# A change to a kernel

A Trainium2 kernel in Tile for eight cores. Each change is traced through the code before it is run; then its result is given, and at the end why.

## The inputs

From the reference program:

~~~python
D_MODEL = 1024
BATCH = 1
SEQ = 1024
DEPTH = 1
N_MIXERS = 2
N_HYENA_LAYERS = (DEPTH + N_MIXERS - 1) // N_MIXERS
N_NA_LAYERS = DEPTH // N_MIXERS
GRID_W = 64
RMS_EPS = 1e-6
HY_SHORT_CONV = 3
HY_EMB_DIM = 33
HY_N_BANDS = (HY_EMB_DIM - 1) // 2
HY_FILTER_WIDTH = 64
HY_FAST_DECAY_PCT = 0.3
HY_SLOW_DECAY_PCT = 1.5
HY_DECAY_TARGET = 1e-2
NA_HEADS = 16
NA_HEAD_DIM = D_MODEL // NA_HEADS
NA_KH = 8
NA_KW = 16
FFN_HIDDEN = -(-8 * D_MODEL // (3 * 256)) * 256
kernel_name = "hybrid_hyena_natten_encoder"
_drawn_inputs = setup_float32
def setup_float32(seed: int = 0) -> dict:
    key = jax.random.key(0)
    ks = iter(jax.random.split(key, 40))
    nrm = lambda shape, scale: scale * jax.random.normal(next(ks), shape, jnp.float32)
    D, F, NH, NN = D_MODEL, FFN_HIDDEN, N_HYENA_LAYERS, N_NA_LAYERS
    base_decay = jnp.abs(jnp.linspace(math.log(HY_DECAY_TARGET) / HY_SLOW_DECAY_PCT,
                                      math.log(HY_DECAY_TARGET) / HY_FAST_DECAY_PCT, D, dtype=jnp.float32))
    return {
        "x": nrm((BATCH, SEQ, D), 1.0),
        "norm_mix": 1.0 + nrm((DEPTH, D), 0.02),
        "norm_ffn": 1.0 + nrm((DEPTH, D), 0.02),
        "norm_final": 1.0 + nrm((D,), 0.02),
        "hy_w_in": nrm((NH, D, 3 * D), D ** -0.5),
        "hy_b_in": nrm((NH, 3 * D), 0.02),
        "hy_conv_w": nrm((NH, HY_SHORT_CONV, 3 * D), HY_SHORT_CONV ** -0.5),
        "hy_conv_b": nrm((NH, 3 * D), 0.02),
        "hy_f_w1": nrm((NH, HY_EMB_DIM, HY_FILTER_WIDTH), HY_EMB_DIM ** -0.5),
        "hy_f_b1": nrm((NH, HY_FILTER_WIDTH), 0.02),
        "hy_f_w2": nrm((NH, HY_FILTER_WIDTH, HY_FILTER_WIDTH), HY_FILTER_WIDTH ** -0.5),
        "hy_f_b2": nrm((NH, HY_FILTER_WIDTH), 0.02),
        "hy_f_w3": nrm((NH, HY_FILTER_WIDTH, HY_FILTER_WIDTH), HY_FILTER_WIDTH ** -0.5),
        "hy_f_b3": nrm((NH, HY_FILTER_WIDTH), 0.02),
        "hy_f_freq": 1.0 + nrm((NH, HY_FILTER_WIDTH), 0.02),
        "hy_f_wout": nrm((NH, HY_FILTER_WIDTH, 2 * D), HY_FILTER_WIDTH ** -0.5),
        "hy_decay": base_decay * (1.0 + nrm((NH, 2, D), 0.05)),
        "hy_skip": nrm((NH, D), 0.5),
        "hy_w_out": nrm((NH, D, D), D ** -0.5),
        "hy_b_out": nrm((NH, D), 0.02),
        "na_w_qkv": nrm((NN, D, 3 * D), D ** -0.5),
        "na_b_qkv": nrm((NN, 3 * D), 0.02),
        "na_rpb": nrm((NN, NA_HEADS, 2 * NA_KH - 1, 2 * NA_KW - 1), 0.02),
        "na_w_o": nrm((NN, D, D), D ** -0.5),
        "na_b_o": nrm((NN, D), 0.02),
        "ffn_w_gate": nrm((DEPTH, D, F), D ** -0.5),
        "ffn_w_up": nrm((DEPTH, D, F), D ** -0.5),
        "ffn_w_down": nrm((DEPTH, F, D), F ** -0.5),
    }
def setup_float32(seed=0):
    import zlib
    import numpy as np
    out = dict(_drawn_inputs(seed))
    spreads = {}
    factors = {'norm_mix': 3.148,
     'norm_ffn': 12.898,
     'norm_final': 8.961,
     'hy_b_in': 3.52,
     'hy_conv_b': 3.364,
     'hy_f_b1': 8.0,
     'hy_f_b2': 8.0,
     'hy_f_b3': 8.0,
     'hy_f_freq': 8.0,
     'hy_decay': 3.354,
     'hy_b_out': 22.552}
    for name, (base, spread) in spreads.items():
        noise = np.random.default_rng([zlib.crc32(name.encode()), seed]).standard_normal(out[name].shape)
        drawn = base * np.exp(spread * noise) if base else spread * noise
        out[name] = __import__('jax').numpy.asarray(drawn.astype(out[name].dtype))
    for name, factor in factors.items():
        out[name] = (out[name] * factor).astype(out[name].dtype)
    return out
def setup_inputs():
    return {k: jnp.asarray(v).astype(jnp.bfloat16) for k, v in setup_float32(0).items()}
~~~

## The kernel

This version passes the check below.

~~~python
import numpy as np
import ml_dtypes
from concourse import mybir
import concourse.bass as bass
from concourse.replica_groups import get_cc_xor_peer_info
BF = mybir.dt.bfloat16
F32 = mybir.dt.float32
ACT = mybir.ActivationFunctionType
ALU = mybir.AluOpType
EPS = 1e-6
ALL = [list(range(8))]
TWO_PI = 6.283185
MAGIC = 12582912.0
C8 = ("core_a", "core_b", "hbm")
NF = 4
SETS = ((0, 64), (64, 128))
def input_shard_spec():
    return {
        "hy_decay": (None, None, C8),
        "hy_skip": (None, C8),
        "ffn_w_gate": (None, None, "hbm"),
        "ffn_w_up": (None, None, "hbm"),
        "ffn_w_down": (None, "hbm", None),
    }
def _consts():
    bf = ml_dtypes.bfloat16
    n = np.arange(512)[:, None].astype(np.float64)
    j = np.arange(512)[None, :].astype(np.float64)
    th = np.pi * (2 * n + 1) * (4 * j + 1) / 4096.0
    mp = np.cos(th) + np.sin(th)
    mm = np.cos(th) - np.sin(th)
    perm = np.concatenate([np.arange(0, 512, 2), np.arange(1, 512, 2)])
    th1 = np.pi * (perm[:, None] + 1.0) * (4 * j + 1) / 2048.0
    cc, ss = np.cos(th1), np.sin(th1)
    def chunk(m):
        return m.reshape(4, 128, 512).transpose(1, 0, 2)
    fwd = np.stack([chunk(mp), chunk(mm)], axis=1)
    filt = np.stack([chunk(cc), chunk(ss)], axis=1)
    inv = np.stack([chunk(mp.T), chunk(mm.T)], axis=1)
    pos = np.concatenate([perm + 1, 1023 - perm])
    pos[1023] = 0
    L = 1024
    t = np.linspace(0.0, 1.0, L, dtype=np.float32).astype(np.float64)
    w = 2.0 * np.pi * np.arange(L) / L
    bands = np.linspace(1e-4, 15, 16)
    feat = np.concatenate([t[:, None], np.cos(bands[None] * w[:, None]), -np.sin(bands[None] * w[:, None])], axis=1)
    feat = feat[pos].T
    c0 = np.zeros((128, 592), np.float32)
    c0[0:33, 0:512] = feat[:, 0:512]
    c0[64:97, 0:512] = feat[:, 512:1024]
    c16 = c0[:, 512:528]
    c16[:, 0:8] = -t[pos].reshape(8, 128).T
    p = np.arange(128)
    c16[:, 8] = np.where(p % 2 == 0, 1.0, -1.0)
    c16[:, 9] = -c16[:, 8]
    c16[:, 10] = -0.5
    c0[:, 528:592] = np.eye(128).astype(bf).view(np.float32)
    return dict(
        fwd=np.ascontiguousarray(fwd).astype(bf),
        filt=np.ascontiguousarray(filt).astype(bf),
        inv=np.ascontiguousarray(inv).astype(bf),
        c0=c0,
    )
def kernel(tc, ins, outs):
    nc = tc.nc
    K = _consts()
    dr = {k: nc.inline_tensor(v, name="cst_" + k) for k, v in K.items()}
    out = outs[0]
    class Ordered:
        def __init__(self, eng):
            self.eng = eng
        def __getattr__(self, name):
            f = getattr(self.eng, name)
            return lambda *a, **k: tc.keep_in_program_order(f(*a, **k))
    vec, act, pool, pe = Ordered(nc.vector), Ordered(nc.scalar), Ordered(nc.gpsimd), Ordered(nc.tensor)
    sb = tc.alloc_tile_pool(name="sb", bufs=1)
    tmp = tc.alloc_tile_pool(name="tmp", bufs=2)
    psA = tc.alloc_tile_pool(name="psA", bufs=4, space=bass.MemoryType.PSUM)
    psB = tc.alloc_tile_pool(name="psB", bufs=4, space=bass.MemoryType.PSUM)
    turn = [0]
    def bank(name, shape=(128, 512), dt=F32, pool=None):
        if pool is None:
            turn[0] += 1
            pool = (psA, psB)[turn[0] % 2]
        return pool.tile(list(shape), dt, tag="b", name=name)
    def bankB(name, shape=(128, 512), dt=F32):
        return bank(name, shape, dt, psB)
    share = {
        "y1": "hh", "x1T": "hh", "xr": "ha", "h2X": "E", "aT": "win", "prr": "sq0", "prs": "sq1", "PQ": "muk", "GR": "hm01",
        "x2T": "hm01", "of": "muk", "x2g": "R1", "sq3": "R2", "x1g": "v", "sqT": "sq2", "sq3t": "s", "sq4": "v", "sq5": "x0g", "sq6": "R1", "sq7": "R2",
        "wd0": "filt", "wd1": "fwd", "oall0": "xT0", "oall1": "xT1",
    }
    def T(shape, dt, name):
        return sb.tile(list(shape), dt, name=name, tag=share.get(name, name))
    def after(inst, *deps):
        for d in deps:
            tc.add_manual_dep(inst.ins, d.ins.name, mybir.DependencyInfo(mybir.DependencyClass.Sync, mybir.DependencyReason.DATA), reason="hold")
    def load(out_, in_, *deps):
        d = nc.sync.dma_start(out=out_, in_=in_)
        tc.keep_in_program_order(d)
        after(d, *deps)
        return d
    mm, tr = pe.matmul, pe.transpose
    act.preload_act_table(ACT.Exp)
    dec = T([128, 2, 128], BF, "dec")
    act.dma_start(out=dec[:], in_=ins["hy_decay"][0:1].broadcast_to([128, 2, 128]))
    c16 = T([128, 16], F32, "c16")
    act.dma_start(out=c16[:], in_=dr["c0"][:, 512:528])
    c0 = T([128, 592], F32, "c0")
    act.dma_start(out=c0[:], in_=dr["c0"][:, :])
    w1d = T([112, 64], BF, "w1d")
    vec.memset(w1d[:], 0.0)
    for h in range(2):
        act.dma_start(out=w1d[64 * h:64 * h + 33, :], in_=ins["hy_f_w1"][0])
    rowsM = T([4, 128], BF, "rowsM")
    rowsG = T([8, 128], BF, "rowsG")
    load(rowsG[:], ins["norm_mix"].rearrange("o (c p) -> (o c) p", p=128))
    load(rowsM[3:4, :].rearrange("p (h c) -> p h c", h=2), ins["hy_f_b3"][0:1, :].unsqueeze(1).broadcast_to([1, 2, 64]))
    pid = nc.sync.partition_id()
    ch = bass.ds(pid * 128, 128)
    win = T([128, 8, 3, 128], BF, "win")
    wv = ins["hy_w_in"][0].rearrange("(k p) (g c) -> p k g c", p=128, g=3)
    xT = [T([128, 4, 1024], BF, "xT%d" % i) for i in range(2)]
    xv = ins["x"][0]
    xc = lambda c: xT[c // 4][:, c % 4, :]
    def loadx(i):
        tc.keep_in_program_order(nc.sync.dma_start_transpose(out=xT[i // 2][:, 2 * (i % 2):2 * (i % 2) + 2, :], in_=xv[:, 256 * i:256 * i + 256]))
    load(win[:, :, 2, :], wv[:, :, 2, ch])
    loadx(0)
    loadx(1)
    load(win[:, :, 1, :], wv[:, :, 1, ch])
    loadx(2)
    loadx(3)
    load(win[:, :, 0, :], wv[:, :, 0, ch])
    feat = c0[0:112, 0:512]
    ident = c0[:, 528:592].bitcast(BF)
    sgE = c16[:, 8:9]
    sgO = c16[:, 9:10]
    neg_half = c16[:, 10:11]
    w2d = T([128, 64], BF, "w2d")
    w3d = T([128, 64], BF, "w3d")
    rowsB = T([16, 128], BF, "rowsB")
    rowsL = T([24, 128], BF, "rowsL")
    wout2 = T([128, 2, 128], BF, "wout2")
    warm = T([128, 512], BF, "warm")
    vec.memset(warm[:], 1.0)
    def busy(n):
        pb = bank("pb")
        for _ in range(n):
            mm(pb[:], lhsT=warm[:, 0:128], rhs=warm[:], start=True, stop=True)
    def rowm(i, k):
        pool.dma_start(out=rowsM[i:i + 1, :].rearrange("p (h c) -> p h c", h=2), in_=ins[k][0:1, :].unsqueeze(1).broadcast_to([1, 2, 64]))
    for i, k in enumerate(("hy_f_freq", "hy_f_b1", "hy_f_b2")):
        rowm(i, k)
    for wd_, k in ((w2d, "hy_f_w2"), (w3d, "hy_f_w3")):
        for h in range(2):
            pool.dma_start(out=wd_[64 * h:64 * h + 64, :], in_=ins[k][0])
    mask2 = T([128, 128], BF, "mask2")
    vec.memset(mask2[:], 0.0)
    vec.memset(mask2[0:64, 0:64], 1.0)
    vec.memset(mask2[64:128, 64:128], 1.0)
    ones = T([128, 1], BF, "ones")
    vec.memset(ones[:], 1.0)
    zero8 = T([128, 8], BF, "zero8")
    vec.memset(zero8[:], 0.0)
    busy(9)
    dabs = T([128, 256], F32, "dabs")
    dec2 = dec[:].rearrange("p a b -> p (a b)")
    vec.scalar_tensor_tensor(out=dabs[:], in0=dec2, scalar=-1.0, in1=dec2, op0=ALU.mult, op1=ALU.max)
    E = T([128, 8, 256], BF, "E")
    for c in range(8):
        act.activation(out=E[:, c], in_=dabs[:], func=ACT.Exp, scale=c16[:, c:c + 1])
    act.preload_act_table(ACT.Silu)
    sq = [T([128, 1024], BF, "sq3t" if c == 3 else "sq%d" % c) for c in range(8)]
    def square(c):
        if c in (6,):
            vec.tensor_tensor(out=sq[c][:], in0=xc(c), in1=xc(c), op=ALU.mult)
        elif c in (1,):
            pool.tensor_tensor(out=sq[c][:], in0=xc(c), in1=xc(c), op=ALU.mult)
        else:
            act.activation(out=sq[c][:], in_=xc(c), func=ACT.Square)
    filt = T([128, 2, 4, 512], BF, "filt")
    load(filt[:], dr["filt"][:, :, :, :])
    load(rowsL[0:8, :], ins["norm_ffn"].rearrange("o (c p) -> (o c) p", p=128))
    load(rowsL[8:16, :], ins["norm_final"].rearrange("(c p) -> c p", p=128))
    load(rowsL[16:24, :], ins["hy_b_out"].rearrange("o (c p) -> (o c) p", p=128))
    xO = T([128, 8, 128], BF, "xO")
    for i in range(2):
        load(xO[:, 4 * i:4 * i + 4, :], xT[i][:, :, ch])
    fwd = T([128, 2, 4, 512], BF, "fwd")
    load(fwd[:], dr["fwd"][:, :, :, :])
    inv = T([128, 2, 4, 512], BF, "inv")
    load(inv[:], dr["inv"][:, :, :, :])
    wo = T([128, 8, 1024], BF, "wo")
    wov = ins["hy_w_out"][0].rearrange("(k p) d -> p k d", p=128)
    for i in range(2):
        load(wo[:, 4 * i:4 * i + 4], wov[:, 4 * i:4 * i + 4])
    wgv = ins["ffn_w_gate"][0].rearrange("(k p) f -> p k f", p=128)
    wuv = ins["ffn_w_up"][0].rearrange("(k p) f -> p k f", p=128)
    wdv = ins["ffn_w_down"][0].rearrange("(k p) d -> p k d", p=128)
    gu = []
    def load_gu(q, *deps):
        f0, f1 = 256 * q, min(256 * q + 256, 1408)
        t = T([128, 2, 8, f1 - f0], BF, "gu%d" % q)
        load(t[:, 0], wgv[:, :, f0:f1], *deps)
        load(t[:, 1], wuv[:, :, f0:f1], *deps)
        gu.append(t)
    load_gu(0)
    load_gu(1)
    load_gu(2)
    prM = bankB("prM", (128, 4), BF)
    tr(prM[:], rowsM[:], ident[0:4, 0:4])
    colsM = T([128, 4], F32, "colsM")
    vec.tensor_copy(out=colsM[:], in_=prM[:])
    s1 = T([128, 1], F32, "s1")
    vec.tensor_scalar(out=s1[:], in0=colsM[:, 0:1], scalar1=1.0 / (2 * np.pi), scalar2=None, op0=ALU.mult)
    s2 = T([128, 3], F32, "s2")
    vec.tensor_scalar(out=s2[:], in0=colsM[:, 1:4], scalar1=s1[:], scalar2=None, op0=ALU.mult)
    wf = []
    def wfold(w, p):
        t = T([p, 2, 64], F32, "wf%d" % len(wf))
        vec.tensor_tensor(out=t[:], in0=w[:].unsqueeze(1).broadcast_to([p, 2, 64]), in1=mask2[0:p].rearrange("p (a b) -> p a b", a=2), op=ALU.mult)
        wf.append(t)
    muk = T([128, 2, 512], F32, "muk")
    hm01 = T([128, 2, 512], F32, "hm01")
    h3 = T([128, 512], BF, "h3")
    hin = lambda l, c: feat[:, c] if l == 0 else hm01[:, l - 1, c]
    pm = {}
    def mlp_mm(l):
        for i in range(2):
            c = slice(256 * i, 256 * i + 256)
            pm[i] = bankB("pm%d%d" % (l, i), (128, 256))
            mm(pm[i][:], lhsT=wf[l][:].rearrange("p a b -> p (a b)"), rhs=hin(l, c), start=True, stop=True)
    def mlp_act(l):
        for i in range(2):
            c = slice(256 * i, 256 * i + 256)
            u, k = muk[:, 0, c], muk[:, 1, c]
            vec.tensor_scalar(out=u, in0=pm[i][:], scalar1=s1[:], scalar2=s2[:, l:l + 1], op0=ALU.mult, op1=ALU.add)
            vec.tensor_scalar(out=k, in0=u, scalar1=MAGIC, scalar2=MAGIC, op0=ALU.add, op1=ALU.subtract)
            vec.tensor_tensor(out=u, in0=u, in1=k, op=ALU.subtract)
            act.activation(out=hm01[:, l, c] if l < 2 else h3[:, c], in_=u, func=ACT.Sin, scale=TWO_PI)
    pz = {}
    def inproj(g, c0_, c1_):
        for hf in range(2):
            if c0_ == 0:
                pz[g, hf] = bank("pz%d%d" % (g, hf), pool=psA if g else psB)
            for c in range(c0_, c1_):
                mm(pz[g, hf][:], lhsT=win[:, c, g, :], rhs=xc(c)[:, 512 * hf:512 * hf + 512], start=(c == 0), stop=(c == 7))
    g1c = T([128, 8], BF, "g1c")
    def gain(g, eng, a, b):
        eng.tensor_tensor(out=win[:, a:b, g, :], in0=win[:, a:b, g, :], in1=g1c[:, a:b].unsqueeze(2).broadcast_to([128, b - a, 128]), op=ALU.mult)
    ms1 = T([128, 2, 8], F32, "ms1")
    def stats(i):
        pst = bankB("pst%d" % i, (128, 8))
        mm(pst[:], lhsT=warm[:, 0:128], rhs=zero8[:], start=True, stop=False)
        for c in range(4 * i, 4 * i + 4):
            for b in range(8):
                mm(pst[:, b:b + 1], lhsT=sq[c][:, 128 * b:128 * b + 128], rhs=ones[:], start=False, stop=(c == 4 * i + 3 and b == 7))
        return pst
    def evict_z(g, z):
        for hf in range(2):
            vec.tensor_tensor(out=z[:, 1 + 512 * hf:513 + 512 * hf], in0=pz[g, hf][:], in1=rbc1[:, 512 * hf:512 * hf + 512], op=ALU.mult)
    def conv(g, z):
        pc = []
        for hf in range(2):
            p = bank("pc%d%d" % (g, hf))
            for k in range(3):
                mm(p[:], lhsT=dg[g, k][:], rhs=z[:, 512 * hf + k:512 * hf + k + 512], start=(k == 0), stop=(k == 2))
            pc.append(p)
        return pc
    prG = bankB("prG", (128, 8), BF)
    tr(prG[:], rowsG[:], ident[0:8, 0:8])
    busy(2)
    wfold(w1d, 112)
    vec.tensor_copy(out=g1c[:], in_=prG[:])
    mlp_mm(0)
    gain(2, vec, 0, 4)
    mlp_act(0)
    wfold(w2d, 128)
    chp = bass.ds(nc.gpsimd.partition_id() * 128, 128)
    pool.dma_start(out=rowsB[0:9, :], in_=ins["hy_conv_w"].rearrange("o k (g c) -> (o k g) c", g=3)[:, chp])
    pool.dma_start(out=rowsB[9:12, :], in_=ins["hy_b_in"].rearrange("o (g c) -> (o g) c", g=3)[:, chp])
    pool.dma_start(out=rowsB[12:15, :], in_=ins["hy_conv_b"].rearrange("o (g c) -> (o g) c", g=3)[:, chp])
    pool.dma_start(out=rowsB[15:16, :], in_=ins["hy_skip"][:, :])
    for h in range(2):
        pool.dma_start(out=wout2[64 * h:64 * h + 64], in_=ins["hy_f_wout"][0].rearrange("w (d c) -> w d c", d=2)[:, :, chp])
    gain(2, pool, 4, 8)
    square(1)
    gain(1, pool, 4, 8)
    inproj(2, 0, 2)
    inproj(2, 2, 4)
    mlp_mm(1)
    gain(1, vec, 0, 4)
    square(0)
    mlp_act(1)
    wfold(w3d, 128)
    inproj(1, 0, 4)
    square(2)
    square(3)
    prB = bankB("prB", (128, 16), BF)
    tr(prB[:], rowsB[:], ident[0:16, 0:16])
    colsB = T([128, 16], F32, "colsB")
    vec.tensor_copy(out=colsB[:], in_=prB[:])
    zt = [T([128, 1026], BF, "zt%d" % i) for i in range(3)]
    for g in range(3):
        vec.tensor_scalar(out=zt[g][:, 0:1026:1025], in0=colsB[:, 9 + g:10 + g].broadcast_to([128, 2]), scalar1=-1.0, scalar2=None, op0=ALU.mult)
    cbias = T([128, 3], F32, "cbias")
    vec.tensor_tensor(out=cbias[:], in0=colsB[:, 0:3], in1=colsB[:, 3:6], op=ALU.add)
    vec.tensor_tensor(out=cbias[:], in0=cbias[:], in1=colsB[:, 6:9], op=ALU.add)
    vec.tensor_tensor(out=cbias[:], in0=cbias[:], in1=colsB[:, 9:12], op=ALU.mult)
    vec.tensor_tensor(out=cbias[:], in0=cbias[:], in1=colsB[:, 12:15], op=ALU.add)
    dg = {}
    for g in (2, 1):
        for k in range(3):
            dg[g, k] = T([128, 128], BF, "dg%d%d" % (g, k))
            pool.tensor_scalar(out=dg[g, k][:], in0=ident, scalar1=colsB[:, 3 * k + g:3 * k + g + 1], scalar2=None, op0=ALU.mult)
    gain(0, pool, 0, 8)
    inproj(2, 4, 6)
    inproj(1, 4, 6)
    square(4)
    mlp_mm(2)
    mlp_act(2)
    square(5)
    inproj(2, 6, 8)
    inproj(1, 6, 8)
    pst = stats(0)
    square(6)
    vec.tensor_scalar(out=ms1[:, 0], in0=pst[:], scalar1=1.0 / 1024.0, scalar2=EPS, op0=ALU.mult, op1=ALU.add)
    square(7)
    v = T([128, 1024], BF, "v")
    s = T([128, 1024], BF, "s")
    x0g = T([128, 1024], BF, "x0g")
    pst = stats(1)
    vec.scalar_tensor_tensor(out=ms1[:, 1], in0=pst[:], scalar=1.0 / 1024.0, in1=ms1[:, 0], op0=ALU.mult, op1=ALU.add)
    rs1 = T([128, 8], F32, "rs1")
    pool.tensor_tensor(out=rs1[:], in0=ms1[:, 1], in1=neg_half.broadcast_to([128, 8]), op=ALU.pow)
    identN = T([128, 128], BF, "identN")
    pool.tensor_scalar(out=identN[:], in0=ident, scalar1=-1.0, scalar2=None, op0=ALU.mult)
    for k in range(3):
        dg[0, k] = T([128, 128], BF, "dg0%d" % k)
    p00 = bankB("p00", (128, 1))
    mm(p00[:], lhsT=wout2[64:128, 0, :], rhs=h3[64:128, 511:512], start=True, stop=True)
    h00 = T([128, 1], F32, "h00")
    vec.tensor_copy(out=h00[:], in_=p00[:])
    vec.memset(h3[64:128, 511:512], 0.0)
    hh = T([128, 8, 256], BF, "hh")
    for q in range(4):
        ph = bankB("ph%d" % q, (128, 2, 256))
        for i in range(2):
            c = 2 * q + i
            b0 = 64 * (c // 4)
            mm(ph[:, i, :], lhsT=h3[b0:b0 + 64, 128 * (c % 4):128 * (c % 4) + 128],
               rhs=wout2[b0:b0 + 64].rearrange("p a b -> p (a b)"), start=True, stop=True)
        vec.tensor_tensor(out=hh[:, 2 * q:2 * q + 2, :], in0=ph[:], in1=E[:, 2 * q:2 * q + 2, :], op=ALU.mult)
    rs1h = T([128, 8], BF, "rs1h")
    vec.tensor_copy(out=rs1h[:], in_=rs1[:])
    ha = T([128, 8, 256], BF, "ha")
    prL = bankB("prL", (128, 24), BF)
    tr(prL[:], rowsL[:], ident[0:24, 0:24])
    colsL = T([128, 24], F32, "colsL")
    vec.tensor_copy(out=colsL[:], in_=prL[:])
    g2c, gfc, boc = colsL[:, 0:8], colsL[:, 8:16], colsL[:, 16:24]
    inproj(0, 0, 4)
    rbc1 = T([128, 1024], F32, "rbc1")
    for hf in range(2):
        prb1 = bankB("prb1%d" % hf, (128, 4, 128))
        for b in range(4):
            mm(prb1[:, b, :], lhsT=rs1h[:, 4 * hf + b:4 * hf + b + 1].broadcast_to([128, 128]), rhs=ident, start=True, stop=True)
        act.copy(out=rbc1[:, 512 * hf:512 * hf + 512], in_=prb1[:].rearrange("p a b -> p (a b)"))
    inproj(0, 4, 8)
    act.activation(out=ha[:], in_=hh[:], func=ACT.Abs)
    h00a = T([128, 1], F32, "h00a")
    act.activation(out=h00a[:], in_=h00[:], func=ACT.Abs)
    evict_z(2, zt[2])
    evict_z(1, zt[1])
    RC = T([128, 4, 2, 128], BF, "RC")
    RS = T([128, 4, 2, 128], BF, "RS")
    h0 = hh[:, :, 0:128]
    h1 = hh[:, :, 128:256]
    vec.tensor_tensor(out=RC[:, :, 0, :], in0=h0[:, 0:4], in1=h1[:, 0:4], op=ALU.add)
    pool.tensor_tensor(out=RS[:, :, 1, :], in0=h0[:, 0:4], in1=h1[:, 0:4], op=ALU.subtract)
    pool.tensor_tensor(out=RS[:, :, 0, :], in0=h0[:, 4:8], in1=h1[:, 4:8], op=ALU.add)
    vec.tensor_tensor(out=RC[:, :, 1, :], in0=h0[:, 4:8], in1=h1[:, 4:8], op=ALU.subtract)
    pc = conv(2, zt[2])
    for hf in range(2):
        act.activation(out=v[:, 512 * hf:512 * hf + 512], in_=pc[hf][:], func=ACT.Identity, bias=cbias[:, 2:3])
    pc = conv(1, zt[1])
    vec.scalar_tensor_tensor(out=s[:, 0:512], in0=pc[0][:], scalar=cbias[:, 1:2], in1=v[:, 0:512], op0=ALU.add, op1=ALU.mult)
    vec.scalar_tensor_tensor(out=s[:, 1023:511:-1], in0=pc[1][:], scalar=cbias[:, 1:2], in1=v[:, 512:1024], op0=ALU.add, op1=ALU.mult)
    evict_z(0, zt[0])
    for k in range(3):
        pool.tensor_scalar(out=dg[0, k][:], in0=ident, scalar1=colsB[:, 3 * k:3 * k + 1], scalar2=None, op0=ALU.mult)
    yrecv = T([128, 8, 128], BF, "yrecv")
    h2X = T([128, 2, 8, 128], BF, "h2X")
    prr = T([128, 8, 128], BF, "prr")
    oall = [T([128, 4, 1024], BF, "oall%d" % i) for i in range(2)]
    for o in oall:
        pool.memset(o[:].rearrange("p a b -> p (a b)").bitcast(F32), 0.0)
    GR = T([128, 4, 2, 2, 128], BF, "GR")
    def spectrum(jc):
        js = slice(128 * jc, 128 * jc + 128)
        pg = bank("pg%d" % jc, (128, 2, 2, 128))
        for par in range(2):
            for c in (2 * par, 2 * par + 1):
                mm(pg[:, par], lhsT=filt[:, 0, c, js], rhs=RC[:, c], start=(c == 2 * par), stop=False)
            for c in (2 * par, 2 * par + 1):
                mm(pg[:, par], lhsT=filt[:, 1, c, js], rhs=RS[:, c], start=False, stop=(par == 0 and c == 1))
        mm(pg[:, 1, 0, :], lhsT=warm[:, 0:128], rhs=Dk[:], start=False, stop=True)
        od = tmp.tile([128, 2, 128], F32, tag="od", name="od")
        act.copy(out=od[:], in_=pg[:, 1])
        vec.tensor_tensor(out=GR[:, jc, :, 0, :], in0=pg[:, 0], in1=od[:], op=ALU.add)
        vec.tensor_tensor(out=GR[:, jc, 0, 1, :], in0=od[:, 0], in1=pg[:, 0, 0], op=ALU.subtract)
        vec.tensor_tensor(out=GR[:, jc, 1, 1, :], in0=pg[:, 0, 1], in1=od[:, 1], op=ALU.subtract)
    psum_s = bank("ps_s", (128, 1))
    for c in range(8):
        for d in range(2):
            mm(psum_s[:], lhsT=ha[:, c, 128 * d:128 * d + 128], rhs=ones[:], start=(c == 0 and d == 0), stop=(c == 7 and d == 1))
    ssum = T([128, 1], F32, "ssum")
    vec.tensor_tensor(out=ssum[:], in0=psum_s[:], in1=h00a[:], op=ALU.add)
    ginv = T([128, 1], F32, "ginv")
    vec.reciprocal(out=ginv[:], in_=ssum[:])
    vec.tensor_scalar(out=ginv[:], in0=ginv[:], scalar1=1.0 / 2048.0, scalar2=None, op0=ALU.mult)
    dcol = T([128, 1], F32, "dcol")
    vec.scalar_tensor_tensor(out=dcol[:], in0=colsB[:, 15:16], scalar=ssum[:], in1=h00[:], op0=ALU.mult, op1=ALU.add)
    Dk = T([128, 128], BF, "Dk")
    pool.tensor_scalar(out=Dk[:], in0=ident, scalar1=dcol[:], scalar2=None, op0=ALU.mult)
    spectrum(0)
    psP = bank("psP", (128, 4, 128))
    psM = bank("psM", (128, 4, 128))
    for p, idn in ((psP, ident), (psM, identN)):
        for c in range(4):
            mm(p[:, c, :], lhsT=s[:, 128 * c:128 * c + 128], rhs=ident, start=True, stop=False)
            mm(p[:, c, :], lhsT=s[:, 512 + 128 * c:640 + 128 * c], rhs=idn[:], start=False, stop=True)
    R1 = T([128, 4, 2, 128], BF, "R1")
    R2 = T([128, 4, 2, 128], BF, "R2")
    vec.tensor_copy(out=R1[:, :, 0, :], in_=psP[:])
    act.activation(out=R1[:, :, 1, :], in_=psM[:], func=ACT.Copy, scale=sgE)
    vec.tensor_copy(out=R2[:, :, 0, :], in_=psM[:])
    act.activation(out=R2[:, :, 1, :], in_=psP[:], func=ACT.Copy, scale=sgO)
    PQ = T([128, 4, 2, 256], BF, "PQ")
    def forward(jc):
        pp = bank("pp%d" % jc, (128, 2, 256))
        for q, R in enumerate((R1, R2)):
            for c in range(4):
                mm(pp[:, q, :], lhsT=fwd[:, q, c, 128 * jc:128 * jc + 128], rhs=R[:, c].rearrange("p a b -> p (a b)"), start=(c == 0), stop=(c == 3))
        act.copy(out=PQ[:, jc], in_=pp[:])
    U = T([128, 4, 3, 128], BF, "U")
    V = T([128, 4, 3, 128], BF, "V")
    def product(hj):
        js = slice(2 * hj, 2 * hj + 2)
        P, Q = PQ[:, js, 0, :], PQ[:, js, 1, :]
        Gr = GR[:, js, 0].rearrange("p j a b -> p j (a b)")
        Gn = GR[:, js, 1].rearrange("p j a b -> p j (a b)")
        t1 = tmp.tile([128, 2, 256], BF, tag="t1", name="t1")
        t2 = tmp.tile([128, 2, 256], BF, tag="t2", name="t2")
        vec.tensor_tensor(out=t1[:], in0=P, in1=Gr, op=ALU.mult)
        vec.tensor_tensor(out=t2[:], in0=Q, in1=Gn, op=ALU.mult)
        vec.tensor_tensor(out=U[:, js, 0:2, :], in0=t1[:].rearrange("p j (a b) -> p j a b", a=2), in1=t2[:].rearrange("p j (a b) -> p j a b", a=2), op=ALU.add)
        t3 = tmp.tile([128, 2, 256], BF, tag="t1", name="t3")
        t4 = tmp.tile([128, 2, 256], BF, tag="t2", name="t4")
        vec.tensor_tensor(out=t3[:], in0=Q, in1=Gr, op=ALU.mult)
        vec.tensor_tensor(out=t4[:], in0=P, in1=Gn, op=ALU.mult)
        vec.tensor_tensor(out=V[:, js, 0:2, :], in0=t3[:].rearrange("p j (a b) -> p j a b", a=2), in1=t4[:].rearrange("p j (a b) -> p j a b", a=2), op=ALU.subtract)
        vec.tensor_scalar(out=V[:, js, 2, :], in0=V[:, js, 1, :], scalar1=-1.0, scalar2=None, op0=ALU.mult)
        vec.tensor_scalar(out=U[:, js, 2, :], in0=U[:, js, 1, :], scalar1=-1.0, scalar2=None, op0=ALU.mult)
    for jc in range(1, 4):
        spectrum(jc)
    forward(0)
    forward(1)
    product(0)
    forward(2)
    forward(3)
    product(1)
    pc = conv(0, zt[0])
    act.activation(out=x0g[:, 0:512], in_=pc[0][:], func=ACT.Identity, bias=cbias[:, 0:1])
    act.activation(out=x0g[:, 1023:511:-1], in_=pc[1][:], func=ACT.Identity, bias=cbias[:, 0:1])
    ym = [bank("ym%d" % i, (128, 256)) for i in range(2)]
    yp = [bank("yp%d" % i, (128, 256)) for i in range(2)]
    def inverse(y, i, jc, A, ca, B, cb, sg):
        a, b = 256 * i, 256 * i + 256
        mm(y[:], lhsT=A[:, jc, 0, :], rhs=inv[:, ca, jc, a:b], start=(jc == 0), stop=False)
        mm(y[:, 0::2], lhsT=B[:, jc, 2 - sg, :], rhs=inv[:, cb, jc, a:b:2], start=False, stop=False)
        mm(y[:, 1::2], lhsT=B[:, jc, 1 + sg, :], rhs=inv[:, cb, jc, a + 1:b:2], start=False, stop=(jc == 3))
    def inv_m(i, jc):
        inverse(ym[i], i, jc, V, 1, U, 0, 1)
    def inv_p(i, jc):
        inverse(yp[i], i, jc, U, 0, V, 1, 0)
    em = T([128, 512], F32, "em")
    for jc in (0, 1):
        for i in range(2):
            inv_m(i, jc)
            inv_p(i, jc)
    for i in range(2):
        for jc in (2, 3):
            inv_m(i, jc)
        act.activation(out=em[:, 256 * i:256 * i + 256], in_=ym[i][:], func=ACT.Copy, scale=ginv[:])
        for jc in (2, 3):
            inv_p(i, jc)
    busy(11)
    ysend = T([128, 1024], BF, "ysend")
    yt = T([128, 1024], BF, "yt")
    for i in range(2):
        a, b = 256 * i, 256 * i + 256
        vec.scalar_tensor_tensor(out=yt[:, a:b], in0=yp[i][:], scalar=ginv[:], in1=em[:, a:b], op0=ALU.mult, op1=ALU.add)
        vec.scalar_tensor_tensor(out=yt[:, 512 + a:512 + b], in0=yp[i][:], scalar=ginv[:], in1=em[:, a:b], op0=ALU.mult, op1=ALU.subtract)
        vec.tensor_tensor(out=ysend[:, a:b], in0=yt[:, a:b], in1=x0g[:, a:b], op=ALU.mult)
        vec.tensor_tensor(out=ysend[:, 1023 - a:1023 - b:-1], in0=yt[:, 512 + a:512 + b], in1=x0g[:, 512 + a:512 + b], op=ALU.mult)
    with tc.collective(replica_groups=ALL, shared_outs=[yrecv[:], h2X[:], prr[:], oall[0][:], oall[1][:]], sems=8, alternate_barrier_sems=True) as cc:
        def pair_send(dst, src, sem):
            for arm in tc.SwitchCoreId([mybir.EngineType.Pool], n=128):
                i = get_cc_xor_peer_info(arm.logical, 1, node_id_4=arm.node_id_4)
                cc.remote_dma(dst, src, remote_sem=sem, pid=i.peer_pid, routing_id=i.peer_routing_id, dma_engine_mask=i.peer_dma_mask)
            cc.wait_inc(sem, 16, acquire=[dst])
        inc = cc.remote_dma_broadcast_einops(yrecv[:], ysend[:].rearrange("p (s f) -> p s f", s=8), remote_sem=cc.sems[0], rearrange="R p S f -> S p R f")
        cc.wait_inc(cc.sems[0], inc, acquire=[yrecv[:]])
        x1T = T([128, 8, 128], F32, "x1T")
        x1g = T([128, 8, 128], BF, "x1g")
        sqT = T([128, 8, 128], BF, "sqT")
        pms = bank("pms", (128, 1))
        for dc in range(8):
            pw = bank("pw%d" % dc, (128, 128))
            for r in range(8):
                mm(pw[:], lhsT=wo[:, r, 128 * dc:128 * dc + 128], rhs=yrecv[:, r, :], start=(r == 0), stop=(r == 7))
            vec.scalar_tensor_tensor(out=x1T[:, dc, :], in0=pw[:], scalar=boc[:, dc:dc + 1], in1=xO[:, dc, :], op0=ALU.add, op1=ALU.add)
            act.activation(out=x1g[:, dc, :], in_=x1T[:, dc, :], func=ACT.Copy, scale=g2c[:, dc:dc + 1])
            pool.tensor_tensor(out=sqT[:, dc, :], in0=x1T[:, dc, :], in1=x1T[:, dc, :], op=ALU.mult)
        aT = T([128, 11, 2, 128], BF, "aT")
        rbc = T([128, 128], F32, "rbc")
        def gate_up_mm(hc, rhs, n):
            w = gu[hc // 2]
            i = hc % 2
            pf = bank("pf", (128, 2, n))
            for m in range(2):
                for k in range(8):
                    mm(pf[:, m, :], lhsT=w[:, m, k, 128 * i:128 * i + 128], rhs=rhs(k), start=(k == 0), stop=(k == 7))
            return pf
        def gate_up_ev(pf, n, rb, dst):
            g_, u_ = pf[:, 0, :], pf[:, 1, :]
            if rb:
                gt = tmp.tile([128, 2, 128], F32, tag="gt", name="gt")
                vec.tensor_tensor(out=gt[:], in0=pf[:], in1=rbc[:].unsqueeze(1).broadcast_to([128, 2, 128]), op=ALU.mult)
                g_, u_ = gt[:, 0, :], gt[:, 1, :]
            sl = tmp.tile([128, 256], BF, tag="sl", name="sl")
            act.activation(out=sl[:, 0:n], in_=g_, func=ACT.Silu)
            vec.tensor_tensor(out=dst, in0=u_, in1=sl[:, 0:n], op=ALU.mult)
        own = lambda k: x1g[:, k, :]
        pf0 = gate_up_mm(0, own, 128)
        for dc in range(8):
            mm(pms[:], lhsT=sqT[:, dc, :], rhs=ones[:], start=(dc == 0), stop=(dc == 7))
        ms2 = T([128, 1], F32, "ms2")
        vec.tensor_scalar(out=ms2[:], in0=pms[:], scalar1=1.0 / 1024.0, scalar2=EPS, op0=ALU.mult, op1=ALU.add)
        rs2 = T([128, 1], F32, "rs2")
        pool.tensor_tensor(out=rs2[:], in0=ms2[:], in1=neg_half, op=ALU.pow)
        rs2h = T([128, 1], BF, "rs2h")
        vec.tensor_copy(out=rs2h[:], in_=rs2[:])
        pf1 = gate_up_mm(1, own, 128)
        prb = bank("prb", (128, 128))
        mm(prb[:], lhsT=rs2h[:].broadcast_to([128, 128]), rhs=ident, start=True, stop=True)
        act.copy(out=rbc[:], in_=prb[:])
        for i in range(2):
            h2i = vec.tensor_tensor(out=h2X[:, 0, 4 * i:4 * i + 4, :], in0=x1g[:, 4 * i:4 * i + 4, :], in1=rbc[:].unsqueeze(1).broadcast_to([128, 4, 128]), op=ALU.mult)
        pair_send(h2X[:, 1], h2X[:, 0], cc.sems[1])
        for q in range(3, 6):
            load_gu(q, h2i)
        wd = [T([128, n, 1024], BF, "wd%d" % i) for i, n in enumerate((4, 4, 3))]
        for i, n in enumerate((4, 4, 3)):
            load(wd[i][:], wdv[:, 4 * i:4 * i + n], h2i)
        gate_up_ev(pf0, 128, True, aT[:, 0, 0, :])
        gate_up_ev(pf1, 128, True, aT[:, 1, 0, :])
        for hc in range(2, NF):
            gate_up_ev(gate_up_mm(hc, own, 128), 128, True, aT[:, hc, 0, :])
        for hc in range(NF, 11):
            gate_up_ev(gate_up_mm(hc, lambda k: h2X[:, :, k, :], 256), 256, False, aT[:, hc].rearrange("p a b -> p (a b)"))
        for hc in range(NF):
            gate_up_ev(gate_up_mm(hc, lambda k: h2X[:, 1, k, :], 128), 128, False, aT[:, hc, 1, :])
        prs = T([128, 8, 128], BF, "prs")
        xr = T([128, 8, 128], F32, "xr")
        order = list(range(NF, 11)) + list(range(NF))
        def down(dst, dc, side, t0, t1):
            for n, hc in enumerate(order):
                mm(dst, lhsT=wd[hc // 4][:, hc % 4, 128 * dc:128 * dc + 128], rhs=aT[:, hc, side, t0:t1], start=(n == 0), stop=(n == 10))
        for i in range(2):
            cs = slice(4 * i, 4 * i + 4)
            pd = bank("pd%d" % i, (128, 4, 128))
            for d in range(4):
                down(pd[:, d, :], 4 * i + d, 1, 0, 128)
            act.copy(out=prs[:, cs], in_=pd[:])
            pair_send(prr[:, cs], prs[:, cs], cc.sems[2 + i])
        for i in range(2):
            cs = slice(4 * i, 4 * i + 4)
            vec.tensor_tensor(out=xr[:, cs], in0=x1T[:, cs], in1=prr[:, cs], op=ALU.add)
        x2T = T([128, 8, 128], F32, "x2T")
        x2g = T([128, 8, 128], BF, "x2g")
        sq3 = T([128, 8, 128], BF, "sq3")
        of = T([64, 2, 1024], BF, "of")
        ov = out[0].rearrange("(r t) d -> t r d", t=128)
        po = {}
        def rows_mm(t, i):
            t0, t1 = SETS[t]
            p = po[t, i] = bank("po%d%d" % (t, i), (128, 4, t1 - t0))
            for d in range(4):
                down(p[:, d, :], 4 * i + d, 0, t0, t1)
        def rows_ev(t, i):
            t0, t1 = SETS[t]
            cs = slice(4 * i, 4 * i + 4)
            vec.tensor_tensor(out=x2T[:, cs, t0:t1], in0=po[t, i][:], in1=xr[:, cs, t0:t1], op=ALU.add)
            act.activation(out=sq3[:, cs, t0:t1], in_=x2T[:, cs, t0:t1], func=ACT.Square, scale=1.0 / 32.0)
            vec.tensor_tensor(out=x2g[:, cs, t0:t1], in0=x2T[:, cs, t0:t1], in1=gfc[:, cs].unsqueeze(2).broadcast_to([128, 4, t1 - t0]), op=ALU.mult)
        def rows_out(t):
            t0, t1 = SETS[t]
            n = t1 - t0
            pm3 = bank("pm3%d" % t, (n, 1))
            for dc in range(8):
                mm(pm3[:], lhsT=sq3[:, dc, t0:t1], rhs=ones[:], start=(dc == 0), stop=(dc == 7))
            ms3 = T([n, 1], F32, "ms3%d" % t)
            vec.tensor_scalar(out=ms3[:], in0=pm3[:], scalar1=EPS, scalar2=None, op0=ALU.add)
            rs3 = T([n, 1], F32, "rs3%d" % t)
            pool.tensor_tensor(out=rs3[:], in0=ms3[:], in1=neg_half[0:n], op=ALU.pow)
            o = of[0:n, t, :]
            for i in range(2):
                pt3 = bank("pt3%d%d" % (t, i), (n, 4, 128), BF)
                for d in range(4):
                    tr(pt3[:, d, :], x2g[:, 4 * i + d, t0:t1], ident)
                src = pt3[:].rearrange("p a b -> p (a b)")
                if i == 0:
                    vec.tensor_scalar(out=o[:, 0:512], in0=src, scalar1=rs3[:], scalar2=None, op0=ALU.mult)
                else:
                    act.activation(out=o[:, 512:1024], in_=src, func=ACT.Copy, scale=rs3[:])
            for arm in tc.SwitchCoreId([mybir.EngineType.Pool], n=128):
                rank = arm.logical % 8
                if rank:
                    p = get_cc_xor_peer_info(arm.logical, rank, node_id_4=arm.node_id_4)
                    cc.remote_dma(oall[rank // 4][t0:t1, rank % 4, :], o, remote_sem=cc.sems[4 + 2 * t + rank // 4], pid=p.peer_pid, routing_id=p.peer_routing_id, dma_engine_mask=p.peer_dma_mask)
                else:
                    cc.wait_inc(cc.sems[4 + 2 * t], 48, acquire=[oall[0][t0:t1]])
                    cc.wait_inc(cc.sems[5 + 2 * t], 32, acquire=[oall[1][t0:t1]])
            load(ov[t0:t1, 0, :], o)
            load(ov[t0:t1, 1:4, :], oall[0][t0:t1, 1:4])
            load(ov[t0:t1, 4:8, :], oall[1][t0:t1])
        rows_mm(0, 0)
        rows_ev(0, 0)
        rows_mm(0, 1)
        rows_ev(0, 1)
        rows_mm(1, 0)
        rows_out(0)
        rows_ev(1, 0)
        rows_mm(1, 1)
        rows_ev(1, 1)
        rows_out(1)
    psB.release()
    psA.release()
    tmp.release()
    sb.release()
~~~

## The check

Each version is built for the chip and then run in the instruction-level simulator with its race detector on. The run must end, and the outputs must be finite and agree with the reference within bounds. A version can fail by a data race, a semaphore race, a deadlock, NaN or inf, wrong values, a read of memory that it has not written, or a refusal by the build. The simulator fills memory that was never written with NaN and refuses most reads of bytes that still belong to an earlier tile. Tile gives a tile its slot at its first write; tiles of one tag take their slots in the order in which the code first writes them, while other ready work may be reordered; a deadlock over slots is found when the kernel is built.

## Change 1, to the kernel above

~~~diff
--- before.py
+++ after.py
@@ -76,12 +76,13 @@
     sb = tc.alloc_tile_pool(name="sb", bufs=1)
     tmp = tc.alloc_tile_pool(name="tmp", bufs=2)
     psA = tc.alloc_tile_pool(name="psA", bufs=4, space=bass.MemoryType.PSUM)
-    psB = tc.alloc_tile_pool(name="psB", bufs=4, space=bass.MemoryType.PSUM)
+    psB = tc.alloc_tile_pool(name="psB", bufs=2, space=bass.MemoryType.PSUM)
+    psC = tc.alloc_tile_pool(name="psC", bufs=2, space=bass.MemoryType.PSUM)
     turn = [0]
     def bank(name, shape=(128, 512), dt=F32, pool=None):
         if pool is None:
             turn[0] += 1
-            pool = (psA, psB)[turn[0] % 2]
+            pool = (psA, psB, psA, psC)[turn[0] % 4]
         return pool.tile(list(shape), dt, tag="b", name=name)
     def bankB(name, shape=(128, 512), dt=F32):
         return bank(name, shape, dt, psB)
@@ -108,16 +109,14 @@
     act.dma_start(out=c16[:], in_=dr["c0"][:, 512:528])
     c0 = T([128, 592], F32, "c0")
     act.dma_start(out=c0[:], in_=dr["c0"][:, :])
-    w1d = T([112, 64], BF, "w1d")
+    w1d = T([128, 64], BF, "w1d")
     vec.memset(w1d[:], 0.0)
-    for h in range(2):
-        act.dma_start(out=w1d[64 * h:64 * h + 33, :], in_=ins["hy_f_w1"][0])
     rowsM = T([4, 128], BF, "rowsM")
     rowsG = T([8, 128], BF, "rowsG")
-    load(rowsG[:], ins["norm_mix"].rearrange("o (c p) -> (o c) p", p=128))
-    load(rowsM[3:4, :].rearrange("p (h c) -> p h c", h=2), ins["hy_f_b3"][0:1, :].unsqueeze(1).broadcast_to([1, 2, 64]))
     pid = nc.sync.partition_id()
     ch = bass.ds(pid * 128, 128)
+    load(w1d[64:97, :], ins["hy_f_w1"][0])
+    act.dma_start(out=rowsG[:], in_=ins["norm_mix"].rearrange("o (c p) -> (o c) p", p=128))
     win = T([128, 8, 3, 128], BF, "win")
     wv = ins["hy_w_in"][0].rearrange("(k p) (g c) -> p k g c", p=128, g=3)
     xT = [T([128, 4, 1024], BF, "xT%d" % i) for i in range(2)]
@@ -125,8 +124,8 @@
     xc = lambda c: xT[c // 4][:, c % 4, :]
     def loadx(i):
         tc.keep_in_program_order(nc.sync.dma_start_transpose(out=xT[i // 2][:, 2 * (i % 2):2 * (i % 2) + 2, :], in_=xv[:, 256 * i:256 * i + 256]))
+    loadx(0)
     load(win[:, :, 2, :], wv[:, :, 2, ch])
-    loadx(0)
     loadx(1)
     load(win[:, :, 1, :], wv[:, :, 1, ch])
     loadx(2)
@@ -150,11 +149,14 @@
             mm(pb[:], lhsT=warm[:, 0:128], rhs=warm[:], start=True, stop=True)
     def rowm(i, k):
         pool.dma_start(out=rowsM[i:i + 1, :].rearrange("p (h c) -> p h c", h=2), in_=ins[k][0:1, :].unsqueeze(1).broadcast_to([1, 2, 64]))
-    for i, k in enumerate(("hy_f_freq", "hy_f_b1", "hy_f_b2")):
+    def stack(w, k, n):
+        for h in range(2):
+            pool.dma_start(out=w[64 * h:64 * h + n, :], in_=ins[k][0])
+    pool.dma_start(out=w1d[0:33, :], in_=ins["hy_f_w1"][0])
+    for i, k in enumerate(("hy_f_freq", "hy_f_b1", "hy_f_b2", "hy_f_b3")):
         rowm(i, k)
-    for wd_, k in ((w2d, "hy_f_w2"), (w3d, "hy_f_w3")):
-        for h in range(2):
-            pool.dma_start(out=wd_[64 * h:64 * h + 64, :], in_=ins[k][0])
+    stack(w2d, "hy_f_w2", 64)
+    stack(w3d, "hy_f_w3", 64)
     mask2 = T([128, 128], BF, "mask2")
     vec.memset(mask2[:], 0.0)
     vec.memset(mask2[0:64, 0:64], 1.0)
@@ -173,7 +175,7 @@
     act.preload_act_table(ACT.Silu)
     sq = [T([128, 1024], BF, "sq3t" if c == 3 else "sq%d" % c) for c in range(8)]
     def square(c):
-        if c in (6,):
+        if c in (5, 6):
             vec.tensor_tensor(out=sq[c][:], in0=xc(c), in1=xc(c), op=ALU.mult)
         elif c in (1,):
             pool.tensor_tensor(out=sq[c][:], in0=xc(c), in1=xc(c), op=ALU.mult)
@@ -219,7 +221,7 @@
     wf = []
     def wfold(w, p):
         t = T([p, 2, 64], F32, "wf%d" % len(wf))
-        vec.tensor_tensor(out=t[:], in0=w[:].unsqueeze(1).broadcast_to([p, 2, 64]), in1=mask2[0:p].rearrange("p (a b) -> p a b", a=2), op=ALU.mult)
+        vec.tensor_tensor(out=t[:], in0=w[0:p].unsqueeze(1).broadcast_to([p, 2, 64]), in1=mask2[0:p].rearrange("p (a b) -> p a b", a=2), op=ALU.mult)
         wf.append(t)
     muk = T([128, 2, 512], F32, "muk")
     hm01 = T([128, 2, 512], F32, "hm01")
@@ -243,7 +245,7 @@
     def inproj(g, c0_, c1_):
         for hf in range(2):
             if c0_ == 0:
-                pz[g, hf] = bank("pz%d%d" % (g, hf), pool=psA if g else psB)
+                pz[g, hf] = bank("pz%d%d" % (g, hf), pool=psA if g else psC)
             for c in range(c0_, c1_):
                 mm(pz[g, hf][:], lhsT=win[:, c, g, :], rhs=xc(c)[:, 512 * hf:512 * hf + 512], start=(c == 0), stop=(c == 7))
     g1c = T([128, 8], BF, "g1c")
@@ -263,7 +265,7 @@
     def conv(g, z):
         pc = []
         for hf in range(2):
-            p = bank("pc%d%d" % (g, hf))
+            p = bank("pc%d%d" % (g, hf), pool=psA)
             for k in range(3):
                 mm(p[:], lhsT=dg[g, k][:], rhs=z[:, 512 * hf + k:512 * hf + k + 512], start=(k == 0), stop=(k == 2))
             pc.append(p)
@@ -317,16 +319,16 @@
     gain(0, pool, 0, 8)
     inproj(2, 4, 6)
     inproj(1, 4, 6)
+    square(5)
+    square(6)
     square(4)
+    square(7)
     mlp_mm(2)
     mlp_act(2)
-    square(5)
     inproj(2, 6, 8)
     inproj(1, 6, 8)
     pst = stats(0)
-    square(6)
     vec.tensor_scalar(out=ms1[:, 0], in0=pst[:], scalar1=1.0 / 1024.0, scalar2=EPS, op0=ALU.mult, op1=ALU.add)
-    square(7)
     v = T([128, 1024], BF, "v")
     s = T([128, 1024], BF, "s")
     x0g = T([128, 1024], BF, "x0g")
@@ -344,7 +346,7 @@
     vec.tensor_copy(out=h00[:], in_=p00[:])
     vec.memset(h3[64:128, 511:512], 0.0)
     hh = T([128, 8, 256], BF, "hh")
-    for q in range(4):
+    def tap(q):
         ph = bankB("ph%d" % q, (128, 2, 256))
         for i in range(2):
             c = 2 * q + i
@@ -352,6 +354,12 @@
             mm(ph[:, i, :], lhsT=h3[b0:b0 + 64, 128 * (c % 4):128 * (c % 4) + 128],
                rhs=wout2[b0:b0 + 64].rearrange("p a b -> p (a b)"), start=True, stop=True)
         vec.tensor_tensor(out=hh[:, 2 * q:2 * q + 2, :], in0=ph[:], in1=E[:, 2 * q:2 * q + 2, :], op=ALU.mult)
+    tap(0)
+    inproj(0, 0, 2)
+    tap(1)
+    tap(2)
+    inproj(0, 2, 4)
+    tap(3)
     rs1h = T([128, 8], BF, "rs1h")
     vec.tensor_copy(out=rs1h[:], in_=rs1[:])
     ha = T([128, 8, 256], BF, "ha")
@@ -360,7 +368,6 @@
     colsL = T([128, 24], F32, "colsL")
     vec.tensor_copy(out=colsL[:], in_=prL[:])
     g2c, gfc, boc = colsL[:, 0:8], colsL[:, 8:16], colsL[:, 16:24]
-    inproj(0, 0, 4)
     rbc1 = T([128, 1024], F32, "rbc1")
     for hf in range(2):
         prb1 = bankB("prb1%d" % hf, (128, 4, 128))
@@ -384,10 +391,22 @@
     pc = conv(2, zt[2])
     for hf in range(2):
         act.activation(out=v[:, 512 * hf:512 * hf + 512], in_=pc[hf][:], func=ACT.Identity, bias=cbias[:, 2:3])
+    psum_s = bankB("ps_s", (128, 1))
+    for c in range(8):
+        for d in range(2):
+            mm(psum_s[:], lhsT=ha[:, c, 128 * d:128 * d + 128], rhs=ones[:], start=(c == 0 and d == 0), stop=(c == 7 and d == 1))
+    ssum = T([128, 1], F32, "ssum")
+    vec.tensor_tensor(out=ssum[:], in0=psum_s[:], in1=h00a[:], op=ALU.add)
+    ginv = T([128, 1], F32, "ginv")
+    vec.reciprocal(out=ginv[:], in_=ssum[:])
+    vec.tensor_scalar(out=ginv[:], in0=ginv[:], scalar1=1.0 / 2048.0, scalar2=None, op0=ALU.mult)
+    dcol = T([128, 1], F32, "dcol")
+    vec.scalar_tensor_tensor(out=dcol[:], in0=colsB[:, 15:16], scalar=ssum[:], in1=h00[:], op0=ALU.mult, op1=ALU.add)
+    Dk = T([128, 128], BF, "Dk")
+    vec.tensor_scalar(out=Dk[:], in0=ident, scalar1=dcol[:], scalar2=None, op0=ALU.mult)
     pc = conv(1, zt[1])
     vec.scalar_tensor_tensor(out=s[:, 0:512], in0=pc[0][:], scalar=cbias[:, 1:2], in1=v[:, 0:512], op0=ALU.add, op1=ALU.mult)
     vec.scalar_tensor_tensor(out=s[:, 1023:511:-1], in0=pc[1][:], scalar=cbias[:, 1:2], in1=v[:, 512:1024], op0=ALU.add, op1=ALU.mult)
-    evict_z(0, zt[0])
     for k in range(3):
         pool.tensor_scalar(out=dg[0, k][:], in0=ident, scalar1=colsB[:, 3 * k:3 * k + 1], scalar2=None, op0=ALU.mult)
     yrecv = T([128, 8, 128], BF, "yrecv")
@@ -399,7 +418,7 @@
     GR = T([128, 4, 2, 2, 128], BF, "GR")
     def spectrum(jc):
         js = slice(128 * jc, 128 * jc + 128)
-        pg = bank("pg%d" % jc, (128, 2, 2, 128))
+        pg = bank("pg%d" % jc, (128, 2, 2, 128), pool=psB if jc < 2 else None)
         for par in range(2):
             for c in (2 * par, 2 * par + 1):
                 mm(pg[:, par], lhsT=filt[:, 0, c, js], rhs=RC[:, c], start=(c == 2 * par), stop=False)
@@ -411,22 +430,9 @@
         vec.tensor_tensor(out=GR[:, jc, :, 0, :], in0=pg[:, 0], in1=od[:], op=ALU.add)
         vec.tensor_tensor(out=GR[:, jc, 0, 1, :], in0=od[:, 0], in1=pg[:, 0, 0], op=ALU.subtract)
         vec.tensor_tensor(out=GR[:, jc, 1, 1, :], in0=pg[:, 0, 1], in1=od[:, 1], op=ALU.subtract)
-    psum_s = bank("ps_s", (128, 1))
-    for c in range(8):
-        for d in range(2):
-            mm(psum_s[:], lhsT=ha[:, c, 128 * d:128 * d + 128], rhs=ones[:], start=(c == 0 and d == 0), stop=(c == 7 and d == 1))
-    ssum = T([128, 1], F32, "ssum")
-    vec.tensor_tensor(out=ssum[:], in0=psum_s[:], in1=h00a[:], op=ALU.add)
-    ginv = T([128, 1], F32, "ginv")
-    vec.reciprocal(out=ginv[:], in_=ssum[:])
-    vec.tensor_scalar(out=ginv[:], in0=ginv[:], scalar1=1.0 / 2048.0, scalar2=None, op0=ALU.mult)
-    dcol = T([128, 1], F32, "dcol")
-    vec.scalar_tensor_tensor(out=dcol[:], in0=colsB[:, 15:16], scalar=ssum[:], in1=h00[:], op0=ALU.mult, op1=ALU.add)
-    Dk = T([128, 128], BF, "Dk")
-    pool.tensor_scalar(out=Dk[:], in0=ident, scalar1=dcol[:], scalar2=None, op0=ALU.mult)
     spectrum(0)
-    psP = bank("psP", (128, 4, 128))
-    psM = bank("psM", (128, 4, 128))
+    psP = bank("psP", (128, 4, 128), pool=psA)
+    psM = bank("psM", (128, 4, 128), pool=psA)
     for p, idn in ((psP, ident), (psM, identN)):
         for c in range(4):
             mm(p[:, c, :], lhsT=s[:, 128 * c:128 * c + 128], rhs=ident, start=True, stop=False)
@@ -437,6 +443,7 @@
     act.activation(out=R1[:, :, 1, :], in_=psM[:], func=ACT.Copy, scale=sgE)
     vec.tensor_copy(out=R2[:, :, 0, :], in_=psM[:])
     act.activation(out=R2[:, :, 1, :], in_=psP[:], func=ACT.Copy, scale=sgO)
+    evict_z(0, zt[0])
     PQ = T([128, 4, 2, 256], BF, "PQ")
     def forward(jc):
         pp = bank("pp%d" % jc, (128, 2, 256))
@@ -647,6 +654,7 @@
         rows_mm(1, 1)
         rows_ev(1, 1)
         rows_out(1)
+    psC.release()
     psB.release()
     psA.release()
     tmp.release()
~~~

### Trace

1. Hunks in order.
- PSUM pools: `psB` drops from 4 to 2 bufs, `psC` is added with 2, and automatic choice becomes `(psA, psB, psA, psC)[turn % 4]`.
- `w1d` grows to 128 rows; its loads move to sync (rows 64:97) and pool (rows 0:33). `rowsG` moves to the act queue, and `rowsM` row 3 to pool.
- `loadx(0)` precedes the `win` group 2 load.
- `stack` and a fourth `rowm`.
- `square(5)` goes to vec; `wfold` reads `w[0:p]`.
- `pz0x` uses psC; `conv` uses psA.
- Squares 5, 6, 4, 7 come before `mlp_mm(2)`.
- `tap(q)` is interleaved with `inproj(0, ...)`.
- `ps_s` through `Dk` move between conv(2) and conv(1); `Dk` goes to vec.
- `pg0`, `pg1` use psB; `psP`, `psM` use psA; `evict_z(0)` follows the R copies. `psC.release()` is added.

2. PSUM total: 4 + 2 + 2 = 8 banks, and the Trainium skill's PSUM page gives 8 banks of 2 KiB per partition. Each tile is at most one bank: `pg` is 2·2·128·4 = 2048 bytes, `psP` is 4·128·4 = 2048. Releases run psC, psB, psA, tmp, sb, the reverse of allocation. The space fits.

3. Can two psB slots deadlock early? Turn 1 (`busy(9)`) is psB and turn 2 (`busy(2)`) is psA. The explicit psB sequence is prM, prG, pm00, pm01, pm10, pm11, prB, pm20, pm21, pst0, pst1, p00, ph0..ph3, prL, prb10, prb11, ps_s, pg0, pg1.
- pm00 needs a slot freed by the `colsM` copy, and pm01 one freed by the `g1c` copy. Both vec copies stand before `mlp_act(0)`, and neither needs pm.
- pm10 and pm11 need the first `tensor_scalar` reads of pm00 and pm01, which precede them.
- prB needs pm10 read. That vec read is in `mlp_act(1)`, before the `colsB` copy.
- pst0 waits for pm20's read; the vec work that the change puts ahead of that read is squares 5 and 6, which need only xT.
- p00 waits for the `ms1[:, 0]` read of pst0. Each ph is read by its own vec multiply.
- At no point are three psB tiles needed before an earlier one can be read.

4. Late psB: prb10 and prb11 are read by act copies. These wait only for PE and for earlier act work: squares and Sin. ps_s follows conv(2) on PE, while conv(2) needs `evict_z(2)` and `rbc1`, both earlier. `ssum` reads ps_s before pg0 and pg1 need both slots. No backward edge exists.

5. psA: pz20, pz21, pz10, pz11 fill four slots after pb. pc20 and pc21 need two. Do those four stay held? `evict_z(2, zt[2])` reads both pz2 halves before conv(2), since conv(2) reads zt[2]. `evict_z(1, ...)` frees two more. psP and psM take the slots of pc20 and pc21 after the act writes of `v`; `s` needs `v` anyway. This closes.

6. psC holds pz00 and pz01 from `inproj(0, 0, 2)` until the now later `evict_z(0)`. Who asks for psC between? ph, prL, prb, ps_s and pg0 name psB; pc, psP and psM name psA. Turn is still 2, because these calls bypass the counter. After the eviction: pg1 is psB (explicit), pg2 is turn 3 = psC, pg3 turn 4 = psA. The vec order is GR(0), R copies, `evict_z(0)`, GR(1), so pg2's slot is freed by an instruction that needs neither pg1 nor pg2. The longest hold closes on that line.

7. Later turns: pp0 5 B, pp1 6 A, pp2 7 C, pp3 8 A; pc00 and pc01 A; ym0 9 B, ym1 10 A, yp0 11 C, yp1 12 A. psA then needs ym1 and yp1, with pc00 and pc01 read by act: four at most. `busy(11)` is 13 B, beside ym0. pms is 14 A; pw0..pw7 are 15 to 22, each read by its own vec op. pf0 is 23 C and pf1 24 A, prb 25 B; both pf are evicted before pf2 (26 A) and pf3 (27 C). The pf for hc 0..3 of the peer side end at 38; pd0 39 C, pd1 40 A. po00 41 B, po01 42 A, po10 43 C, pm30 44 A, pt300 45 B, pt301 46 A, po11 47 C, pm31 48 A, pt310 49 B, pt311 50 A. po10 is held across `rows_out(0)`, which uses only A and B. No pool overruns.

8. Who writes w1d? `vec.memset(w1d[:], 0.0)` covers 128 rows; then sync writes 64..96 and pool 0..32, disjoint, each after the memset by tracked dependency. `wfold(w1d, 112)` reads rows 0..111: 33..63 and 97..111 are zero. The rhs `feat` has 112 rows, zero in the gaps from `c0`. The mask read has the same 112 rows. Shapes agree, and free size is still 128 bytes, so SBUF does not grow.

9. rowsM: the loop writes i = 0..3 with freq, b1, b2, b3, so `colsM[:, 1:4]` keeps its meaning. rowsG has its act load before `tr(prG...)`. w2d and w3d get rows 0..63 and 64..127 through `stack`. No reader lacks a writer.

10. Transposes all remain on sync. The DMA page warns about two transposing streams; plain DMAs beside a transpose need nothing, and only one transposing stream exists. `win[:, :, 2, :]` is loaded before `gain(2, ...)` reads it.

11. Shared tags after the square move: sq5 (tag x0g), sq4 (v), sq6 (R1), sq7 (R2) are still written first; stats(1) is their last reader, before v, x0g, R1 and R2 are written. sq3t precedes `s`. Tag order is unchanged. The union of sq0..sq3 for stats(0) and 4..7 for stats(1) is complete.

12. Tap interleave: the p00 read of `h3[64:128, 511]` precedes its memset, and tap(3) reads it afterwards. tap(0..3) writes hh chunks 0..7. inproj(0) runs c 0..1, 2..3, 4..7: the tile is created once at c0_ == 0, start at c = 0, stop at c = 7. pz00 and pz01 are in separate banks, so first_mm of one does not clear the other.

13. Normaliser move: `ha` and `h00a` are written by act before ps_s; `h00`, `colsB`, `ssum` precede `dcol`, and `Dk` precedes `spectrum(0)`. `vec.tensor_scalar` with bf16 SBUF input and an fp32 [128,1] scalar is legal. It also removes work from pool only; `Dk` carries its own tracked edge to PE.

14. `evict_z(0)` late: rbc1 has its own tag and is not rewritten; the zt[0] edge columns were written earlier; conv(0) comes after. oall memsets over xT wait for inproj and xO reads, all issued before them, with no dependency on `evict_z(0)`.

15. Collective code and its semaphores are untouched. The riskiest new hold is pz0x in psC, closed by `evict_z(0, zt[0])` standing before `spectrum(2)` asks for psC. Nothing found fails; the forecast is a pass.

Verdict before the run: it passes the check (chance of passing: 91 in 100).

### Result

The version passed the check.

## Why change 1 passed

A near version deadlocked:

~~~text
concourse.bass_interp.DeadlockException: Deadlock detected!
Tile pc20_507 (needed by I-508, InstMatmult from kernel.py::74) is waiting for a slot of tag 'b' of pool 'psC' (bufs=2); all of that tag's slots are held by pz00_444, pz01_447.
If the tiles on a line above must be live at the same time, raise bufs= for their tag or give some of them another tag.
Core 0, ins I-509, InstMatmult from kernel.py::74 deadlocked waiting for instruction I-508, InstMatmult from kernel.py::74 to start in instruction I-509
Core 0, ins I-510, InstMatmult from kernel.py::74 deadlocked waiting for instruction I-509, InstMatmult from kernel.py::74 to start in instruction I-510
[cut]
~~~

From that version to this one (the hunks that bear on the fault; 2 others are left out):

~~~diff
--- before.py
+++ after.py
@@ -264,5 +266,5 @@
         pc = []
         for hf in range(2):
-            p = bank("pc%d%d" % (g, hf))
+            p = bank("pc%d%d" % (g, hf), pool=psA)
             for k in range(3):
                 mm(p[:], lhsT=dg[g, k][:], rhs=z[:, 512 * hf + k:512 * hf + k + 512], start=(k == 0), stop=(k == 2))
@@ -390,5 +392,5 @@
     for hf in range(2):
         act.activation(out=v[:, 512 * hf:512 * hf + 512], in_=pc[hf][:], func=ACT.Identity, bias=cbias[:, 2:3])
-    psum_s = bank("ps_s", (128, 1))
+    psum_s = bankB("ps_s", (128, 1))
     for c in range(8):
         for d in range(2):
@@ -417,5 +419,5 @@
     def spectrum(jc):
         js = slice(128 * jc, 128 * jc + 128)
-        pg = bank("pg%d" % jc, (128, 2, 2, 128))
+        pg = bank("pg%d" % jc, (128, 2, 2, 128), pool=psB if jc < 2 else None)
         for par in range(2):
             for c in (2 * par, 2 * par + 1):
@@ -430,6 +432,6 @@
         vec.tensor_tensor(out=GR[:, jc, 1, 1, :], in0=pg[:, 0, 1], in1=od[:, 1], op=ALU.subtract)
     spectrum(0)
-    psP = bank("psP", (128, 4, 128))
-    psM = bank("psM", (128, 4, 128))
+    psP = bank("psP", (128, 4, 128), pool=psA)
+    psM = bank("psM", (128, 4, 128), pool=psA)
     for p, idn in ((psP, ident), (psM, identN)):
         for c in range(4):
~~~

The tightest place is `psC`: it has two slots, and `inproj(0, 0, 2)` fills both with pz00 and pz01. They are freed only by `evict_z(0, zt[0])`, which now stands after the R1 and R2 copies. On the in-order vector engine those copies need psP and psM, and these need `s`, hence conv(2) and conv(1). So no PSUM tile first written between those points may ask for `psC`.

The near version shows what happens otherwise. `turn` is 2 after the two early `busy` calls, so `bank("pc%d%d" % (g, hf))` takes turn 3, index 3 of `(psA, psB, psA, psC)`. The message names exactly this: pc20 waits for pool 'psC', held by pz00 and pz01. The cycle is pc20, conv(2), `v`, `s`, psP and psM, the R copies, `evict_z(0)`, then the slot.

This version names a pool for each tile in the interval that the near version left to the rotation: `pool=psA` for conv, `bankB` for ps_s, `pool=psB if jc < 2 else None` for pg0, `pool=psA` for psP and psM. With conv alone moved, ps_s would be the next to take turn 3 (not run). Turn 3 now falls to pg2, first written by the tensor engine after psM; the vector work that frees its slot needs neither pg1 nor pg2. The slot rule comes from Tile and the message, the rotation from the code.

The trace in hindsight. The forecast was right. Step 6 decided it: it asked who requests `psC` while pz00 and pz01 are held, found every tile in the interval pinned to another pool, kept `turn` at 2 and gave pg2 turn 3. The near version's message confirms that this hold was the real risk. Steps 3 to 5 close the same interval in `psB` and `psA`, and step 7's turn numbers through 50 recount correctly. The pass settles the slot doubts at the build and the moved `w1d` loads in the simulator; it settles nothing about a chip.

To carry over. When a PSUM pool is split and an eviction is moved later, recount the rotation counter for every tile first written between the held tiles' first write and their eviction, and check that none draws from the full pool if the eviction depends on it.
